# A change to a kernel

A Trainium2 kernel in raw Bass. Each change is traced through the code before it is run; then its result is given, and at the end why.

## The inputs

From the reference program:

~~~python
D_MODEL = 1024
BATCH = 1
SEQ = 1024
DEPTH = 1
MIX_WIDTH = D_MODEL
ATT_WIDTH = MIX_WIDTH // 2
SGU_WIDTH = MIX_WIDTH - ATT_WIDTH
DIFF_HEADS = 4
DIFF_HEAD_DIM = ATT_WIDTH // DIFF_HEADS // 2
DIFF_VALUE_DIM = 2 * DIFF_HEAD_DIM
ROPE_DIM = DIFF_HEAD_DIM // 4
ROPE_THETA = 500000.0
QBLOCK = 128
SGU_GROUPS = 4
SGU_GROUP_WIDTH = SGU_WIDTH // SGU_GROUPS
CHUNK = 128
Q_COLS = DIFF_HEADS * 2 * DIFF_HEAD_DIM
K_COLS = DIFF_HEADS * 2 * DIFF_HEAD_DIM
V_COLS = DIFF_HEADS * DIFF_VALUE_DIM
IN_COLS = Q_COLS + K_COLS + V_COLS + 2 * SGU_WIDTH
N_GROUPS = 4
EXPERTS_PER_GROUP = 8
N_EXPERTS = N_GROUPS * EXPERTS_PER_GROUP
TOP_K_IN_GROUP = 2
D_FF_EXPERT = D_MODEL // 2
RMS_EPS = 1e-6
NEG_INF = -1e30
kernel_name = "hymba_diffattn_sgu_hmoe_layer"
~~~

The reference program's inputs, by name, type and shape:

~~~text
x: float32 [1, 1024, 1024]
positions: int32 [1, 1024]
norm_mix_g: float32 [1, 1024]
w_in: float32 [1, 1024, 2560]
q_norm_g: float32 [1, 64]
k_norm_g: float32 [1, 64]
lambda_q1: float32 [1, 64]
lambda_k1: float32 [1, 64]
lambda_q2: float32 [1, 64]
lambda_k2: float32 [1, 64]
diff_out_norm_g: float32 [1, 128]
sgu_ln_g: float32 [1, 512]
sgu_ln_b: float32 [1, 512]
sgu_w: float32 [1, 4, 128, 128]
sgu_b: float32 [1, 4, 128]
sgu_out_norm_g: float32 [1, 4, 128]
w_out: float32 [1, 1024, 1024]
norm_ffn_g: float32 [1, 1024]
router_group_w: float32 [1, 1024, 4]
router_group_b: float32 [1, 4]
router_expert_w: float32 [1, 1024, 32]
router_expert_b: float32 [1, 32]
expert_w_gate: float32 [1, 32, 1024, 512]
expert_w_up: float32 [1, 32, 1024, 512]
expert_w_down: float32 [1, 32, 512, 1024]
~~~

## The kernel

This version passes the check below. Parts that the changes do not touch are left out, as marked.

~~~python
from contextlib import ExitStack
import numpy as np
import concourse.bass as bass
from concourse import mybir
ALU = mybir.AluOpType
ACT = mybir.ActivationFunctionType
AX = mybir.AxisListType
F32 = mybir.dt.float32
F32R = mybir.dt.float32r
BF16 = mybir.dt.bfloat16
I32 = mybir.dt.int32
P = 128
BANK = 512
KB = 1024
D = 1024
SEQ = 1024
T = SEQ // P
KD = D // P
H = 4
DH = 64
QK = 2 * H
ROPE = DH // 4
HALF = ROPE // 2
THETA = 500000.0
G = 4
WB = 512
NB_IN = 5
EPS = 1e-6
LAMBDA_INIT = 0.2
NEG = -1e30
NG, EG = 4, 8
NE = NG * EG
F = 512
OVER = 2 * SEQ // P - 1
NT = NE + OVER + 2
NTHR = SEQ // P - 1
ROUNDS = ((0, 2), (2, 6), (6, OVER))
EMPTY = 1 << 20
SV, SU, Q, K, V = range(5)
COLUMN = {Q: 0, K: 1, V: 2, SU: 3, SV: 4}
STEPS = NB_IN * KD
CHUNKS = 6
AHEAD = 5
CHUNK = 3 * D * F // CHUNKS // P
PROBS = 3
RAW, RING = 8, 4
def build(nc, x, positions, norm_mix_g, w_in, q_norm_g, k_norm_g, lambda_q1, lambda_k1, lambda_q2,
          lambda_k2, diff_out_norm_g, sgu_ln_g, sgu_ln_b, sgu_w, sgu_b, sgu_out_norm_g, w_out,
          norm_ffn_g, router_group_w, router_group_b, router_expert_w, router_expert_b,
          expert_w_gate, expert_w_up, expert_w_down, out):
    ctx = ExitStack()
    with ctx:
        hn2_dram = nc.dram_tensor("hn2_rows", [SEQ, D], F32).ap()
        y_dram = nc.dram_tensor("expert_rows", [2 * SEQ, D], F32).ap()
        base = -(-nc.sbuf_base // 64) * 64
        A = base + 31 * KB
        B = A + 64 * KB
        C = B + 80 * KB
        at_const = [base]
        def place(name, shape, dt, offset):
            return nc.alloc_sbuf_tensor_at(name, shape, dt, offset=offset)
        def const(name, shape, dt):
            size = int(np.prod(shape[1:])) * (2 if dt == BF16 else 4)
            t = place(name, shape, dt, at_const[0])
            at_const[0] += -(-size // 32) * 32
            assert at_const[0] <= A, name
            return t
        ident = const("ident", [P, P], F32)
        identb = const("identb", [P, P], BF16)
        causal = const("causal", [P, P], BF16)
        earlier = const("earlier", [P, P], BF16)
        onesb = const("onesb", [P, P], BF16)
        at_gmix = at_const[0]
        gmix = const("gmix", [P, D], F32)
        gffn = const("gffn", [P, D], F32)
        at_ln = at_const[0]
        lng = const("lng", [P, WB], F32)
        lnb = const("lnb", [P, WB], F32)
        gsgu = const("gsgu", [P, WB], F32)
        gatt = const("gatt", [P, P], F32)
        gq = const("gq", [P, DH], F32)
        gk = const("gk", [P, DH], F32)
        lam4 = const("lam4", [P, 4, DH], F32)
        lam = const("lam", [P, 8], F32)
        wsT = const("wsT", [P, G, P], F32)
        bs = const("bs", [P, G], F32)
        router = const("router", [P, KD, NG + NE], F32)
# ... lines 88 to 109 left out
        mixc = const("mixc", [P, H * T], F32)
        hn_hi = place("hn_hi", [P, KD, SEQ], F32R, A)
        hn_lo = place("hn_lo", [P, KD, SEQ], F32R, A + 32 * KB)
        qT = place("qT", [P, H, SEQ], F32, A)
        kT = place("kT", [P, H, SEQ], F32, A + 16 * KB)
# ... lines 115 to 127 left out
        xin = place("xin", [P, T, D], F32, B + 40 * KB)
        xs = place("xs", [P, 2, D], F32, B + 16 * KB)
        sq1 = place("sq1", [P, D], F32, B + 24 * KB)
        wsm = place("wsm", [P, G, P], F32, B + 32 * KB)
# ... lines 132 to 134 left out
        mix_lo = [place(f"mix_lo{i}", [P, KD, P], F32R, B + (16 * (1 - i) + 4) * KB) for i in range(2)]
        w_raw = place("w_raw", [P, RAW, WB], F32, C)
        w_hi = place("w_hi", [P, RING, WB], F32R, C + 16 * KB)
        w_lo = place("w_lo", [P, RING, WB], F32R, C + 24 * KB)
        wo_raw = place("wo_raw", [P, KD, D], F32, C)
        wo_lo = place("wo_lo", [P, KD, D], F32R, C)
        wo_hi = [place(f"wo_hi{kk}", [P, D], F32R, at + 4 * KB * (kk % n)) for kk, (at, n) in
                 enumerate(4 * [(A + 48 * KB, 4)] + 2 * [(B + 24 * KB, 2)] + 2 * [(B + 56 * KB, 2)])]
        ew_raw = place("ew_raw", [P, CHUNKS, CHUNK], F32, B)
# ... lines 144 to 152 left out
        R = A + 38 * KB
        at_r = [R]
        def scratch(name, shape, dt=F32):
            size = int(np.prod(shape[1:])) * (2 if dt == BF16 else 4)
            t = place(name, shape, dt, at_r[0])
            at_r[0] += -(-size // 32) * 32
            assert at_r[0] <= A + 48 * KB, name
            return t
        r8 = {n: scratch(n, [P, T]) for n in ("gmax", "gsum", "pgrp", "grank", "m1", "r1", "m2", "r2", "dm", "e2",
                                                "den", "gate1", "gate2")}
# ... lines 163 to 198 left out
        PS = [ctx.enter_context(nc.psum_tensor(f"ps{i}", [P, 2 * BANK], F32)) for i in range(4)]
        def bank(i):
            return PS[i // 2][:, BANK * (i % 2):BANK * (i % 2) + BANK]
        def q_bank(t):
            return bank(6 - 2 * (t % 2))
        def k_bank(t):
            return bank(7 - 2 * (t % 2))
        def sem(name):
            return ctx.enter_context(nc.semaphore(name))
        gmix_in, small_in, wo_in = sem("gmix_in"), sem("small_in"), sem("wo_in")
        hx_in = [sem(f"hx_in{t}") for t in range(T)]
        x_in = [sem(f"x_in{t}") for t in range(T)]
        w_in_sem = [sem(f"w_in{i}") for i in range(RAW)]
        dve_step, pool_step = sem("dve_step"), sem("pool_step")
        ws_out = sem("ws_out")
        made, sin_done, lam_exp, ws_masked, ws_turned, rope_arg, lam_dot = (
            sem(n) for n in ("made", "sin_done", "lam_exp", "ws_masked", "ws_turned", "rope_arg", "lam_dot"))
        ss_ready, xs_ready, x_turned, hn_hi_done, hn_lo_done = (
            sem(n) for n in ("ss_ready", "xs_ready", "x_turned", "hn_hi_done", "hn_lo_done"))
        w_hi_done, w_lo_done, w_used, acc_ready, acc_out = (
# ... lines 219 to 249 left out
        def w_slice(s):
            c = w_cols[s // KD]
            return w_in[0, (s % KD) * P:(s % KD + 1) * P, c * WB:(c + 1) * WB]
        def expert_chunk(e, c):
            w = (expert_w_gate, expert_w_up, expert_w_down)[c // 2]
            rows = w.shape[2] // 2
            return w[0, bass.ds(e, 1), (c % 2) * rows:(c % 2 + 1) * rows, :].rearrange("o (k p) n -> p (o k) n", p=P)
        def by_row(ew, c):
            return ew[:, c, :].rearrange("p (k n) -> p k n", n=F if c < 4 else D)
        SMALL = [(lng[:, :], sgu_ln_g.broadcast_to([P, WB])), (lnb[:, :], sgu_ln_b.broadcast_to([P, WB])),
# ... lines 260 to 272 left out
        def done_groups(u):
            return sum(-(-(w // H + 1) // 4) for w in range(u + 1))
        def more_tiles(engine, tile, first=0):
            for start, end in ROUNDS:
                e = engine.value_load(eidi[0:1, 0, start:start + 1], min_val=0, max_val=NE)
                with engine.If(e < NE):
                    with engine.Fori(first + start, first + end) as o:
                        e = engine.value_load(eidi[0:1, 0, bass.ds(o - first if first else o, 1)], min_val=0,
                                              max_val=NE)
                        with engine.If(e < NE):
                            tile(o)
# ... lines 284 to 289 left out
        def _(sp):
# ... lines 291 to 293 left out
            for s in range(STEPS):
# ... lines 295 to 297 left out
                if s >= RAW:
                    sp.wait_ge(w_lo_done, s - RAW + 1)
                sp.dma_start(w_raw[:, s % RAW, :], w_slice(s)).then_inc(w_in_sem[s % RAW], 16)
            sp.wait_ge(w_used, STEPS)
            sp.dma_start(wo_raw[:, :, :], w_out[0].rearrange("(k p) n -> p k n", p=P)).then_inc(wo_in, 16)
            sp.wait_ge(s_ready, 2 * H * T)
# ... lines 304 to 317 left out
            def load_more(o):
                weights = sp.value_load(eidi[0:1, 1, bass.ds(o, 1)], min_val=0, max_val=NE - 1)
                for c in range(CHUNKS):
                    sp.wait_ge(chunk_used, CHUNKS * (NE - 1) + CHUNKS * o + c + 1)
                    sp.dma_start(by_row(ew_raw, c), expert_chunk(weights, c)).then_inc(ew_in[c], 16)
# ... lines 323 to 331 left out
        def _(pool):
            steps = [0]
            def link(ins):
                steps[0] += 1
                ins.then_inc(pool_step, 1)
                pool.wait_ge(pool_step, steps[0])
            pool.memset(onesb[:, :], 1.0).then_inc(made, 1)
# ... lines 339 to 351 left out
            def rstd(dst, src, n):
                link(pool.tensor_scalar(dst, src, 1.0 / n, EPS, ALU.mult, ALU.add))
                return pool.tensor_tensor(dst, dst, half[:, 0:dst.shape[1]], ALU.pow)
            for t in range(T):
                pool.wait_ge(ss_ready, t + 1)
# ... lines 357 to 372 left out
            def rotate(n):
# ... lines 374 to 384 left out
                pool.wait_ge(pool_step, steps[0])
                pool.tensor_tensor(x1, rp[:, 0], rp[:, 1], ALU.subtract).then_inc(qk_done, 1)
                pool.tensor_tensor(x2, rp[:, 2], rp[:, 3], ALU.add).then_inc(qk_done, 1)
            pool.wait_ge(sin_done, 2)
# ... lines 389 to 395 left out
            rotate(2 * T - 1)
            for kk in range(KD):
                pool.wait_ge(wo_hi_done, kk + 1)
                pool.tensor_tensor(wo_lo[:, kk, :], wo_raw[:, kk, :], wo_hi[kk][:, :].bitcast(F32), ALU.subtract)\
                    .then_inc(wo_lo_done, 1)
            for i, (m, t) in enumerate(normed):
# ... lines 402 to 407 left out
                if m is su:
                    pool.tensor_tensor(su[:, t, :], su[:, t, :], gsgu[:, :], ALU.mult).then_inc(sg_done, 1)
                else:
                    pool.tensor_tensor(mt, mt, gatt[:, :].unsqueeze(1).broadcast_to([P, H, P]), ALU.mult)\
                        .then_inc(att_done, 1)
# ... lines 413 to 428 left out
            for c in range(AHEAD):
                pool.wait_ge(ew_hi_done, c + 1)
                pool.tensor_tensor(ew_lo[:, c, :], ew_raw[:, c, :], ew_hi[:, c, :].bitcast(F32), ALU.subtract)\
                    .then_inc(ew_lo_done, 1)
            pool.wait_ge(slots_ready, 1)
            last_token, last_row = pool.to_reg(SEQ - 1), pool.to_reg(2 * SEQ - 1)
            def fetch_rows(i, is_set, times):
                pool.tensor_copy(idx1[:, :], slots[:, bass.ds(i, 1), 0]).then_inc(is_set, 1)
                for b in range(2):
                    pool.wait_ge(hn2_out[b], 16 * T // 2)
                pool.wait_ge(is_set, times)
                pool.indirect_dma_start(
                    out=xg[:, :], out_offset=None, in_=hn2_dram,
                    in_offset=bass.IndirectOffsetOnAxis(ap=idx1[:, 0:1], axis=0),
                    bounds_check=last_token, oob_is_err=False).then_inc(rows_in, 16)
            def tile(n):
                pool.wait_ge(rows_turned, n + 1)
                pool.tensor_copy(idx2[:, :], slots[:, bass.ds(n - 1, 1), 1]).then_inc(idx2_set, 1)
                fetch_rows(n + 1, idx1_set, n)
                pool.wait_ge(slots_ready, 1)
                pool.wait_ge(ya_done, n)
                pool.wait_ge(yb_done, n)
                pool.wait_ge(idx2_set, n)
                pool.indirect_dma_start(
                    out=y_dram, out_offset=bass.IndirectOffsetOnAxis(ap=idx2[:, 0:1], axis=0),
                    in_=y[:, :], in_offset=None,
                    bounds_check=last_row, oob_is_err=False).then_inc(y_out, 16)
                pool.wait_ge(rows_in, 16 * n + 32)
                pool.wait_ge(y_out, 16 * n)
            fetch_rows(0, idx_first, 1)
            pool.wait_ge(rows_turned, 1)
            pool.wait_ge(rows_in, 16)
            fetch_rows(1, idx_first, 2)
            pool.wait_ge(rows_in, 32)
            with pool.Fori(1, NE + 1) as n:
                tile(n)
            pool.wait_ge(eid_ready, 2)
            more_tiles(pool, tile, NE + 1)
            pool.memset(idx2[:, :], 0).then_inc(moe_done, 1)
        @block.scalar
        def _(act):
            def copy(dst, src):
                return nc.scalar.activation(dst, src, ACT.Copy)
            def square_x(t):
                act.wait_ge(x_in[t], 16)
                if t:
                    act.wait_ge(ss_ready, t)
                nc.scalar.activation(sq1[:, :], xin[:, t, :], ACT.Square,
                                     accum_out=ss[:, t:t + 1]).then_inc(ss_ready, 1)
            def split_w(s):
                act.wait_ge(w_in_sem[s % RAW], 16 * (s // RAW + 1))
                if s >= RING:
                    act.wait_ge(w_used, s - RING + 1)
                copy(w_hi[:, s % RING, :], w_raw[:, s % RAW, :]).then_inc(w_hi_done, 1)
            for t in range(3):
                square_x(t)
            for t in range(T):
                if t + 3 < T:
                    square_x(t + 3)
                act.wait_ge(x_turned, t + 1)
                copy(hn_hi[:, :, P * t:P * t + P], PS[t % 2][:, :].rearrange("p (k n) -> p k n", n=P))\
                    .then_inc(hn_hi_done, 1)
            for s in range(RING):
                split_w(s)
            act.wait_ge(rope_arg, 2)
            nc.scalar.activation(sn[:, :, :], ang[:, 2], ACT.Sin).then_inc(sin_done, 1)
            nc.scalar.activation(cs[:, :, :], ang[:, 3], ACT.Sin).then_inc(sin_done, 1)
            act.wait_ge(lam_dot, 1)
            nc.scalar.activation(lam[:, 2:4], lam[:, 0:2], ACT.Exp).then_inc(lam_exp, 1)
            def evacuate(j):
                for t in range(T):
                    if t < T - 1:
                        act.wait_ge(acc_ready, (T - 1) * j + t + 1)
                    else:
                        act.wait_ge(w_used, KD * (j + 1))
                    dst = {SV: sv, SU: su, Q: q, K: k, V: v}[j]
                    nc.scalar.activation(dst[:, t, :], bank(t), ACT.Gelu if j in (SV, SU) else ACT.Copy)\
                        .then_inc(acc_out, 1)
            for s in range(STEPS):
                if s % KD == KD - 1:
                    evacuate(s // KD)
                if s + RING < STEPS:
                    split_w(s + RING)
            for t in range(T):
                act.wait_ge(qk_turned, 2 * t + 1)
                copy(qT[:, :, P * t:P * t + P], q_bank(t).rearrange("p (h n) -> p h n", n=P)).then_inc(qT_done, 1)
            def exponentials(u, m):
                n = u // H + 1
                act.wait_ge(max_done, 2 * u + m + 1)
                if u >= PROBS:
                    act.wait_ge(a_turned, done_groups(u - PROBS))
                nc.scalar.activation(prob[:, u % PROBS, m, 0:P * n], PS[(2 * u + m) % 3][:, 0:P * n], ACT.Exp,
                                     bias=nmax[:, 2 * u + m:2 * u + m + 1],
                                     accum_out=lsum[:, u, m:m + 1]).then_inc(exp_done, 1)
            def turned_out(u, group):
                w = min(4, u // H + 1 - 4 * group)
                act.wait_ge(a_turned, done_groups(u - 1) + group + 1)
                if u >= 2:
                    act.wait_ge(o_ready, u - 1)
                copy(probT[:, u % 2, 4 * group:4 * group + w, :],
                     bank(6)[:, 0:P * w].rearrange("p (k n) -> p k n", n=P)).then_inc(aT_done, 1)
            def sum_squares(i):
                m, t = normed[i]
                if m is su:
                    act.wait_ge(sg_gated, 2 * G if t >= T // 2 else G)
                else:
                    act.wait_ge(o_done, H * (t + 1))
                act.wait_ge(inv_done, max(2 * T, 2 * T + i - 1))
                for g in range(H):
                    nc.scalar.activation(sq[:, i % 2, P * g:P * g + P], m[:, t, P * g:P * g + P], ACT.Square,
                                         accum_out=sums[:, i % 2, g:g + 1]).then_inc(sums_done, 1)
            def upper_mixed(t):
                act.wait_ge(mix_turned, t + 1)
                copy(mix_hi[t % 2][:, :, :], PS[0][:, :].rearrange("p (k n) -> p k n", n=P))\
                    .then_inc(mix_hi_done, 1)
            act.wait_ge(wo_in, 16)
            exponentials(0, 0)
            exponentials(0, 1)
            for u in range(H * T):
                if u + 1 < H * T:
                    exponentials(u + 1, 0)
                else:
                    upper_mixed(0)
                turned_out(u, 0)
# ... lines 553 to 556 left out
                if u < KD:
                    copy(wo_hi[u][:, :], wo_raw[:, u, :]).then_inc(wo_hi_done, 1)
                if u in norm_at:
                    sum_squares(list(norm_at).index(u))
            sum_squares(2 * T - 1)
            def second_norm(t):
                act.wait_ge(h_ready, 2 * t + 2)
                if t:
                    act.wait_ge(ss2_ready, t)
                nc.scalar.activation(sq2[:, :], h[:, t, :], ACT.Square,
                                     accum_out=ss2[:, t:t + 1]).then_inc(ss2_ready, 1)
            def norm_out(t):
                act.wait_ge(hn2_ready, t + 1)
                act.dma_start(hn2_dram[P * t:P * t + P, :], hn2[:, t % 2, :]).then_inc(hn2_out[t % 2], 16)
                act.wait_ge(h_turned, t + 1)
                if t:
                    act.wait_ge(logits, t)
                copy(hnT2[:, :, :], PS[1][:, :].rearrange("p (k n) -> p k n", n=P)).then_inc(hT_done, 1)
            for t in range(T + 1):
                if t:
# ... lines 577 to 581 left out
            def split_chunks(i, chunks):
                for c in chunks:
                    act.wait_ge(ew_in[c], 16 * i + 16)
                    copy(ew_hi[:, c, :], ew_raw[:, c, :]).then_inc(ew_hi_done, 1)
            def turn_rows(i):
                act.wait_ge(rows_turned, i + 1)
                copy(xT_hi[:, :, :], PS[1][:, :].rearrange("p (k n) -> p k n", n=P)).then_inc(xT_hi_done, 1)
            def tile(i, ahead):
                act.wait_ge(chunk_used, CHUNKS * i + 2)
                nc.scalar.activation(gact[:, :], bank(0), ACT.Silu).then_inc(silu_done, 1)
                split_chunks(i, range(AHEAD, CHUNKS))
                act.wait_ge(hid_turned, i + 1)
                copy(actT_hi[:, :, :], bank(4).rearrange("p (k n) -> p k n", n=P)).then_inc(actT_hi_done, 1)
                turn_rows(i + 1)
                if ahead:
                    split_chunks(i + 1, range(AHEAD - 1))
                act.wait_ge(chunk_used, CHUNKS * i + CHUNKS)
                act.wait_ge(idx2_set, i + 1)
                copy(y[:, 0:BANK], bank(6)).then_inc(ya_done, 1)
                if ahead:
                    split_chunks(i + 1, range(AHEAD - 1, AHEAD))
            act.wait_ge(mixed, 2 * T)
            split_chunks(0, range(AHEAD))
            act.wait_ge(gd_ready, 1)
            nc.scalar.activation(gexp[:, :, :], gd[:, :, :], ACT.Exp).then_inc(gexp_done, 1)
            act.wait_ge(dm_ready, 1)
            nc.scalar.activation(r8["e2"][:, :], r8["dm"][:, :], ACT.Exp).then_inc(e2_done, 1)
            turn_rows(0)
            with act.Fori(0, NE - 1) as i:
                tile(i, True)
            tile(NE - 1, False)
            act.wait_ge(eid_ready, 2)
            def one_more(o):
                split_chunks(o + NE, range(AHEAD))
                tile(o + NE, False)
            more_tiles(act, one_more)
        @block.vector
        def _(dve):
            steps = [0]
            def link(ins):
                steps[0] += 1
                ins.then_inc(dve_step, 1)
                dve.wait_ge(dve_step, steps[0])
            def residual(t, b):
                if b == 0:
                    dve.wait_ge(hx_in[t], 16)
                dve.wait_ge(mixed, 2 * t + b + 1)
                dst = h[:, t, BANK * b:BANK * b + BANK]
                dve.tensor_tensor(dst, bank(4 + b), dst, ALU.add).then_inc(h_ready, 1)
            def take_logits(t):
                dve.wait_ge(logits, t + 1)
                dve.tensor_tensor(lg[:, t, :], bank(6 + t % 2)[:, 0:NG + NE], rbias[:, :], ALU.add).then_inc(lg_done, 1)
            dve.wait_ge(gmix_in, 16)
            def scale_x(t):
                dve.wait_ge(rs_ready, t + 1)
                if t >= 2:
                    dve.wait_ge(x_turned, t - 1)
                dve.scalar_tensor_tensor(out=xs[:, t % 2, :], in0=xin[:, t, :], scalar=rs[:, t:t + 1],
                                         in1=gmix[:, :], op0=ALU.mult, op1=ALU.mult).then_inc(xs_ready, 1)
            def lower(dst, turned, hi, t):
                return dve.tensor_tensor(dst[:, :, P * t:P * t + P],
                                         turned.rearrange("p (k n) -> p k n", n=P),
                                         hi[:, :, P * t:P * t + P].bitcast(F32), ALU.subtract)
            scale_x(0)
            for t in range(T):
                if t + 1 < T:
                    scale_x(t + 1)
                dve.wait_ge(hn_hi_done, t + 1)
                lower(hn_lo, PS[t % 2][:, :], hn_hi, t).then_inc(hn_lo_done, 1)
            def split_w(s):
                dve.wait_ge(w_hi_done, s + 1)
                dve.tensor_tensor(w_lo[:, s % RING, :], w_raw[:, s % RAW, :], w_hi[:, s % RING, :].bitcast(F32),
                                  ALU.subtract).then_inc(w_lo_done, 1)
            for s in range(RING):
                split_w(s)
            dve.wait_ge(small_in, 16 * len(SMALL))
            link(dve.tensor_copy(posf[:, :], posi[:, :]))
            for i in range(HALF):
                link(dve.tensor_scalar(ang[:, 0, :, i], posf[:, :], float(np.float32(THETA ** (-2.0 * i / ROPE))), None,
                                       ALU.mult))
            a0, turns, a2, a3 = (ang[:, i] for i in range(4))
            ROUND = 1.5 * 2.0 ** 23
            T1, T2 = 6.28125, 0.001934051513671875
            T3 = 2 * np.pi - T1 - T2
            link(dve.tensor_scalar(turns, a0, 1 / (2 * np.pi), None, ALU.mult))
            link(dve.tensor_scalar(turns, turns, ROUND, None, ALU.add))
            link(dve.tensor_scalar(turns, turns, ROUND, None, ALU.subtract))
            for c in (T1, T2, float(np.float32(T3))):
                link(dve.scalar_tensor_tensor(out=a0, in0=turns, scalar=-c, in1=a0, op0=ALU.mult, op1=ALU.add))
            LIM = 3.1415925
            dve.tensor_scalar(a2, a0, LIM, -LIM, ALU.min, ALU.max).then_inc(rope_arg, 1)
            link(dve.tensor_scalar(turns, a0, np.pi / 2, None, ALU.is_gt))
            link(dve.tensor_scalar(a3, a0, np.pi / 2, None, ALU.add))
            link(dve.scalar_tensor_tensor(out=a3, in0=turns, scalar=-2 * np.pi, in1=a3, op0=ALU.mult, op1=ALU.add))
            dve.tensor_scalar(a3, a3, LIM, -LIM, ALU.min, ALU.max).then_inc(rope_arg, 1)
            link(dve.tensor_tensor(lam4[:, 0:2, :], lam4[:, 0:2, :], lam4[:, 2:4, :], ALU.mult))
            dve.reduce_sum(lam[:, 0:2], lam4[:, 0:2, :], AX.X).then_inc(lam_dot, 1)
            dve.wait_ge(lam_exp, 1)
            link(dve.tensor_tensor(lam[:, 4:5], lam[:, 3:4], lam[:, 2:3], ALU.subtract))
            link(dve.tensor_scalar(lam[:, 5:6], lam[:, 4:5], -LAMBDA_INIT, None, ALU.add))
            dve.wait_ge(ws_turned, 1)
            dve.tensor_copy(wsT[:, :, :], bank(7).rearrange("p (g n) -> p g n", n=P)).then_inc(ws_out, 1)
            def layer_norm(t):
                dve.wait_ge(acc_out, T * SV + t + 1)
                if t:
                    dve.wait_ge(mv_ready, t)
                link(dve.bn_stats(stat[:, :], sv[:, t, :]))
                dve.bn_aggr(mv[:, t, :], stat[:, :]).then_inc(mv_ready, 1)
            def item(n):
                return (q, k)[n // T][:, n % T, :].rearrange("p (g d) -> p g d", d=DH)
            def norm_sums(n):
                dve.wait_ge(acc_out, T * Q + n + 1)
                if n >= 2:
                    dve.wait_ge(inv_done, n - 1)
                if n:
                    dve.wait_ge(sums_done, n)
                link(dve.tensor_tensor(sq[:, 0, :], item(n), item(n), ALU.mult))
                dve.reduce_sum(sums[:, n % 2, :], sq[:, 0, :].rearrange("p (g d) -> p g d", d=DH), AX.X)\
                    .then_inc(sums_done, 1)
            def scale(n):
                dve.wait_ge(inv_done, n + 1)
                link(dve.tensor_tensor(item(n), item(n), inv[:, n % 2, :].unsqueeze(2).broadcast_to([P, QK, DH]),
                                       ALU.mult))
                dve.tensor_tensor(item(n), item(n), (gq, gk)[n // T][:, :].unsqueeze(1).broadcast_to([P, QK, DH]),
                                  ALU.mult).then_inc(scaled, 1)
            dve.wait_ge(consts_done, 2)
            for s in range(STEPS):
                j, t = s // KD, s % KD
                if s + RING < STEPS:
                    split_w(s + RING)
                if j == SV + 1:
                    layer_norm(t)
# ... lines 714 to 730 left out
            def maximum(u, m):
                n = u // H + 1
                dve.wait_ge(s_ready, 2 * u + m + 1)
                dve.tensor_reduce(nmax[:, 2 * u + m:2 * u + m + 1], PS[(2 * u + m) % 3][:, 0:P * n], AX.X, ALU.max,
                                  negate=True).then_inc(max_done, 1)
            def combine(u):
                n = u // H + 1
                dve.wait_ge(exp_done, 2 * u + 2)
                link(dve.reciprocal(linv[:, u, :], lsum[:, u, :]))
                link(dve.scalar_tensor_tensor(out=mixc[:, u:u + 1], in0=lsum[:, u, 0:1], scalar=lam[:, 5:6],
                                              in1=linv[:, u, 1:2], op0=ALU.mult, op1=ALU.mult))
                dve.scalar_tensor_tensor(out=prob[:, u % PROBS, 0, 0:P * n], in0=prob[:, u % PROBS, 1, 0:P * n],
                                         scalar=mixc[:, u:u + 1], in1=prob[:, u % PROBS, 0, 0:P * n],
                                         op0=ALU.mult, op1=ALU.add).then_inc(a_ready, 1)
            def head_out(u):
                t, hd = u // H, u % H
                dve.wait_ge(o_ready, u + 1)
                dve.tensor_scalar(att[:, t, P * hd:P * hd + P], bank(7)[:, 0:P], linv[:, u, 0:1], None, ALU.mult)\
                    .then_inc(o_done, 1)
            def lower_mixed(t):
                dve.wait_ge(mix_hi_done, t + 1)
                dve.tensor_tensor(mix_lo[t % 2][:, :, :], PS[0][:, :].rearrange("p (k n) -> p k n", n=P),
                                  mix_hi[t % 2][:, :, :].bitcast(F32), ALU.subtract).then_inc(mix_lo_done, 1)
            maximum(0, 0)
            maximum(0, 1)
# ... lines 756 to 768 left out
            def second_norm(t):
                dve.wait_ge(rs2_ready, t + 1)
                if t >= 2:
                    dve.wait_ge(hn2_out[t % 2], 16 * (t // 2))
                    dve.wait_ge(h_turned, t - 1)
                dve.scalar_tensor_tensor(out=hn2[:, t % 2, :], in0=h[:, t, :], scalar=rs2[:, t:t + 1],
                                         in1=gffn[:, :], op0=ALU.mult, op1=ALU.mult).then_inc(hn2_ready, 1)
# ... lines 776 to 790 left out
            def over(m, shape):
                return m.unsqueeze(2).broadcast_to(shape)
            gs, es = [P, T, NG], [P, T, NE]
            link(dve.tensor_reduce(R8["gmax"], lg[:, :, 0:NG], AX.X, ALU.max))
            dve.tensor_tensor(gd[:, :, :], lg[:, :, 0:NG], over(R8["gmax"], gs), ALU.subtract).then_inc(gd_ready, 1)
            dve.wait_ge(gd_ready, 1)
            link(dve.scalar_tensor_tensor(out=grk[:, :, :], in0=gd[:, :, :], scalar=0.0,
# ... lines 798 to 814 left out
            dve.tensor_tensor(cnt[:, :, :], oh1[:, :, :], oh2[:, :, :], ALU.add).then_inc(cnt_ready, 1)
            dve.tensor_tensor(R8["dm"], R8["m2"], R8["m1"], ALU.subtract).then_inc(dm_ready, 1)
            dve.wait_ge(counted, 1)
            link(dve.tensor_copy(total[:, :], bank(7)[:, 0:NE]))
# ... lines 819 to 828 left out
            all_over = before
            link(dve.tensor_tensor(offs[:, :], all_over, nover[:, :], ALU.subtract))
            link(dve.tensor_tensor(offs[:, :], offs[:, :], ecol, ALU.subtract))
            link(dve.tensor_scalar(offs[:, :], offs[:, :], float(NE - 1), float(P), ALU.add, ALU.mult))
            pos = bank(6)[:, 0:T * NE].rearrange("p (t e) -> p t e", e=NE)
# ... lines 834 to 879 left out
            def split_chunks(i, chunks):
                for c in chunks:
                    dve.wait_ge(ew_hi_done, CHUNKS * i + c + 1)
                    dve.tensor_tensor(ew_lo[:, c, :], ew_raw[:, c, :], ew_hi[:, c, :].bitcast(F32), ALU.subtract)\
                        .then_inc(ew_lo_done, 1)
            def turn_rows(i):
                dve.wait_ge(xT_hi_done, i + 1)
                dve.tensor_tensor(xT_lo[:, :, :], PS[1][:, :].rearrange("p (k n) -> p k n", n=P),
                                  xT_hi[:, :, :].bitcast(F32), ALU.subtract).then_inc(xT_lo_done, 1)
            def tile(i, ahead):
                split_chunks(i, range(AHEAD, CHUNKS))
                dve.wait_ge(chunk_used, CHUNKS * i + 4)
                dve.wait_ge(silu_done, i + 1)
                dve.tensor_tensor(hid[:, :], bank(1), gact[:, :], ALU.mult).then_inc(hid_done, 1)
                dve.wait_ge(actT_hi_done, i + 1)
                dve.tensor_tensor(actT_lo[:, :, :], bank(4).rearrange("p (k n) -> p k n", n=P),
                                  actT_hi[:, :, :].bitcast(F32), ALU.subtract).then_inc(actT_lo_done, 1)
                turn_rows(i + 1)
                if ahead:
                    split_chunks(i + 1, range(AHEAD - 1))
                dve.wait_ge(chunk_used, CHUNKS * i + CHUNKS)
                dve.wait_ge(idx2_set, i + 1)
                dve.tensor_copy(y[:, BANK:], bank(7)).then_inc(yb_done, 1)
                if ahead:
                    split_chunks(i + 1, range(AHEAD - 1, AHEAD))
            turn_rows(0)
            with dve.Fori(0, NE - 1) as i:
                tile(i, True)
            tile(NE - 1, False)
            def one_more(o):
                split_chunks(o + NE, range(AHEAD))
                tile(o + NE, False)
            more_tiles(dve, one_more)
            for t in range(T):
                dve.wait_ge(yin_sem[t], 16)
                dve.scalar_tensor_tensor(out=h[:, t, :], in0=yin[:, t, 0, :], scalar=r8["gate1"][:, t:t + 1],
                                         in1=h[:, t, :], op0=ALU.mult, op1=ALU.add).then_inc(h1_done, 1)
                dve.wait_ge(h1_done, t + 1)
                dve.scalar_tensor_tensor(out=h[:, t, :], in0=yin[:, t, 1, :], scalar=r8["gate2"][:, t:t + 1],
                                         in1=h[:, t, :], op0=ALU.mult, op1=ALU.add).then_inc(h2_done, 1)
        @block.tensor
        def _(pe):
            pe.wait_ge(made, 5)
            def turn(dst, src, n=KD):
                for b in range(n):
                    ins = pe.transpose(dst[:, P * b:P * b + P], src[:, P * b:P * b + P], ident[:, :])
                return ins
            for t in range(T):
                pe.wait_ge(xs_ready, t + 1)
                if t >= 2:
                    pe.wait_ge(hn_lo_done, t - 1)
                turn(PS[t % 2][:, :], xs[:, t % 2, :]).then_inc(x_turned, 1)
            pe.wait_ge(ws_masked, 1)
            for g in range(G):
                ins = pe.transpose(bank(7)[:, P * g:P * g + P], wsm[:, g, :], ident[:, :])
            ins.then_inc(ws_turned, 1)
            pe.wait_ge(hn_lo_done, T)
            def project(s, hi, lo):
                j, kk = s // KD, s % KD
                pe.wait_ge(w_lo_done, s + 1)
                for t in range(T):
                    if kk == 0 and j:
                        pe.wait_ge(acc_out, T * (j - 1) + t + 1)
                    if s == 0 and t == 7:
                        pe.wait_ge(ws_out, 1)
                    rows = slice(P * t, P * t + P)
                    w = w_hi[:, s % RING, :]
                    pe.matmul(bank(t), lo[:, kk, rows], w, start=(kk == 0), stop=False)
                    pe.matmul(bank(t), hi[:, kk, rows], w_lo[:, s % RING, :], start=False, stop=False)
                    ins = pe.matmul(bank(t), hi[:, kk, rows], w, start=False, stop=(kk == KD - 1))
                    if kk == KD - 1 and t < T - 1:
                        ins.then_inc(acc_ready, 1)
                ins.then_inc(w_used, 1)
            for s in range(STEPS):
                project(s, hn_hi, hn_lo)
            pe.wait_ge(sv_done, T)
            for i in range(2 * G):
                c0, g = T // 2 * (i // G), i % G
                if i < 6:
                    pe.wait_ge(acc_out, T * (NB_IN - 1) + i + 1)
                else:
                    pe.wait_ge(sg_gated, i - 5)
                pe.matmul(bank(i % 6).rearrange("p (c d) -> p c d", d=P), wsT[:, g, :],
                          sv[:, c0:c0 + T // 2, P * g:P * g + P], start=True, stop=True).then_inc(sg_ready, 1)
            pe.wait_ge(acc_out, NB_IN * T)
            for t in range(T):
                pe.wait_ge(qk_done, 2 * (T + t + 1))
                if t == 1:
                    pe.wait_ge(sg_gated, 6)
                if t >= 2:
                    pe.wait_ge(qT_done, t - 1)
                    pe.wait_ge(kT_done, t - 1)
                turn(q_bank(t), q[:, t, :], H).then_inc(qk_turned, 1)
                turn(k_bank(t), k[:, t, :], H).then_inc(qk_turned, 1)
            pe.wait_ge(qT_done, T)
            pe.wait_ge(kT_done, T)
            pe.wait_ge(sg_gated, 2 * G)
            def scores(u, m):
                t, hd, w = u // H, u % H, 2 * u + m
                n = P * (t + 1)
                if w >= 3:
                    pe.wait_ge(exp_done, w - 2)
                half = slice(DH * m, DH * m + DH)
                for c0 in range(0, n, BANK):
                    c1 = min(n, c0 + BANK)
                    pe.matmul(PS[w % 3][:, c0:c1], qT[half, hd, P * t:P * t + P], kT[half, hd, c0:c1],
                              start=True, stop=(c1 < n))
                pe.matmul(PS[w % 3][:, n - P:n], identb[:, :], causal[:, :], start=False, stop=True)\
                    .then_inc(s_ready, 1)
            def turn_weights(u, group):
                pe.wait_ge(a_ready, u + 1)
                before = done_groups(u - 1) + group
                if before:
                    pe.wait_ge(aT_done, before)
                turn(bank(6), prob[:, u % PROBS, 0, BANK * group:], min(4, u // H + 1 - 4 * group))\
                    .then_inc(a_turned, 1)
            def values(u):
                n, hd = u // H + 1, u % H
                if u:
                    pe.wait_ge(o_done, u)
                pe.wait_ge(aT_done, done_groups(u))
                for b in range(n):
                    ins = pe.matmul(bank(7)[:, 0:P], probT[:, u % 2, b, :], v[:, b, P * hd:P * hd + P],
                                    start=(b == 0), stop=(b == n - 1))
                ins.then_inc(o_ready, 1)
            def product(dst, hi, lo, w_hi, w_lo, first, last):
                pe.matmul(dst, hi, w_hi, start=first, stop=False)
                pe.matmul(dst, hi, w_lo, start=False, stop=False)
                return pe.matmul(dst, lo, w_hi, start=False, stop=last)
            def turn_mixed(t):
                pe.wait_ge(att_done, t + 1)
                pe.wait_ge(sg_done, t + 1)
                if t:
                    pe.wait_ge(mix_lo_done, t)
                turn(PS[0][:, 0:BANK], att[:, t, :], H)
                turn(PS[0][:, BANK:], su[:, t, :], G).then_inc(mix_turned, 1)
            def project_out(t, b):
                pe.wait_ge(mix_lo_done, t + 1)
                if t:
                    pe.wait_ge(h_ready, 2 * t - 1 + b)
                cols = slice(BANK * b, BANK * b + BANK)
                for kk in range(KD):
                    ins = product(bank(4 + b), mix_hi[t % 2][:, kk, :], mix_lo[t % 2][:, kk, :], wo_hi[kk][:, cols],
                                  wo_lo[:, kk, cols], kk == 0, kk == KD - 1)
                ins.then_inc(mixed, 1)
            for u in range(2):
                for m in range(2):
# ... lines 1027 to 1041 left out
            def turn_normed(t):
                pe.wait_ge(hn2_ready, t + 1)
                if t:
                    pe.wait_ge(hT_done, t)
                turn(PS[1][:, :], hn2[:, t % 2, :]).then_inc(h_turned, 1)
            def router_logits(t):
                pe.wait_ge(hT_done, t + 1)
                if t == 0:
                    pe.wait_ge(o_done, H * T)
                if t >= 2:
                    pe.wait_ge(lg_done, t - 1)
                for b in range(KD):
                    ins = pe.matmul(bank(6 + t % 2)[:, 0:NG + NE], hnT2[:, b, :], router[:, b, :],
                                    start=(b == 0), stop=(b == KD - 1))
                ins.then_inc(logits, 1)
            for t in range(T + 1):
                if t + 1 < T:
# ... lines 1059 to 1068 left out
            flat = cnt[:, :, :].rearrange("p t e -> p (t e)")
            pe.matmul(bank(6)[:, 0:T * NE], earlier[:, :], flat, start=True, stop=False)
            for t in range(T):
                if t + 1 < T:
                    later = [P, T - 1 - t, NE]
                    pe.matmul(bank(6)[:, NE * (t + 1):NE * T].rearrange("p (t e) -> p t e", e=NE), onesb[:, :],
                              cnt[:, t:t + 1, :].broadcast_to(later), start=False, stop=(t == T - 2))
                ins = pe.matmul(bank(7)[:, 0:NE], onesb[:, :], cnt[:, t, :], start=(t == 0), stop=(t == T - 1))
            ins.then_inc(counted, 1)
            pe.wait_ge(hot_ready, 3)
            for ct in range(2 * T):
                ins = pe.matmul(bank(5)[:, 0:2 * NT], hot_row[:, ct, :],
                                entries[:, ct, :, :].rearrange("p v n -> p (v n)"), start=(ct == 0),
                                stop=(ct == 2 * T - 1))
            ins.then_inc(table_ready, 1)
            def turn_rows(i, part):
                if part == 0:
                    pe.wait_ge(rows_in, 16 * i + 16)
                cols = slice(BANK * part, BANK * part + BANK)
                ins = turn(PS[1][:, cols], xg[:, cols], KD // 2)
                if part:
                    ins.then_inc(rows_turned, 1)
            def tile(i):
                pe.wait_ge(xT_lo_done, i + 1)
                for side in range(2):
                    for kk in range(KD):
                        c, row = 2 * side + kk // (KD // 2), kk % (KD // 2)
                        if row == 0:
                            pe.wait_ge(ew_lo_done, CHUNKS * i + c + 1)
                        ins = product(bank(side), xT_hi[:, kk, :], xT_lo[:, kk, :], by_row(ew_hi, c)[:, row, :],
                                      by_row(ew_lo, c)[:, row, :], kk == 0, kk == KD - 1)
                        if row == KD // 2 - 1:
                            ins.then_inc(chunk_used, 1)
                turn_rows(i + 1, 0)
                pe.wait_ge(hid_done, i + 1)
                turn(bank(4), hid[:, :], F // P).then_inc(hid_turned, 1)
                turn_rows(i + 1, 1)
                pe.wait_ge(actT_hi_done, i + 1)
                for kk in range(F // P):
                    c, row = 4 + kk // 2, kk % 2
                    if row == 0:
                        pe.wait_ge(ew_lo_done, CHUNKS * i + c + 1)
                    for b in range(2):
                        cols = slice(BANK * b, BANK * b + BANK)
                        for w in (ew_hi, ew_lo):
                            pe.matmul(bank(6 + b), actT_hi[:, kk, :], by_row(w, c)[:, row, cols],
                                      start=(kk == 0 and w is ew_hi), stop=False)
                pe.wait_ge(actT_lo_done, i + 1)
                for kk in range(F // P):
                    for b in range(2):
                        ins = pe.matmul(bank(6 + b), actT_lo[:, kk, :],
                                        by_row(ew_hi, 4 + kk // 2)[:, kk % 2, BANK * b:BANK * b + BANK],
                                        start=False, stop=(kk == F // P - 1))
                    if kk % 2:
                        ins.then_inc(chunk_used, 1)
            pe.wait_ge(lg_done, T)
            pe.wait_ge(slots_ready, 1)
# ... lines 1126 to 1131 left out
_INS = ["x", "positions", "norm_mix_g", "w_in", "q_norm_g", "k_norm_g", "lambda_q1", "lambda_k1", "lambda_q2",
# ... lines 1133 to 1135 left out
def kernel(**inputs):
# ... lines 1137 to 1142 left out
    for name in _INS:
        a = _np.ascontiguousarray(inputs[name])
        arrays[f"in_{name}"] = a
        args.append(nc.dram_tensor(f"in_{name}", a.shape, _mybir.dt.from_np(a.dtype), kind="ExternalInput").ap())
    args.append(nc.dram_tensor("out_0", (1, SEQ, D), F32, kind="ExternalOutput").ap())
# ... lines 1148 to 1151 left out
~~~

## The check

Each version is built for the chip and then run in the instruction-level simulator with its race detector on. The run must end, and the outputs must be finite and agree with the reference within bounds. A version can fail by a data race, a semaphore race, a deadlock, NaN or inf, wrong values, a read of memory that it has not written, or a refusal by the build. The simulator fills memory that was never written with NaN and refuses most reads of bytes that still belong to an earlier tile.

## Change 1, to the kernel above

~~~diff
--- before.py
+++ after.py
@@ -42,6 +42,7 @@
 CHUNKS = 6
 AHEAD = 5
 CHUNK = 3 * D * F // CHUNKS // P
+EARLY = 4
 PROBS = 3
 RAW, RING = 8, 4
 def build(nc, x, positions, norm_mix_g, w_in, q_norm_g, k_norm_g, lambda_q1, lambda_k1, lambda_q2,
@@ -486,10 +487,10 @@
                 if t + 3 < T:
                     square_x(t + 3)
                 act.wait_ge(x_turned, t + 1)
-                copy(hn_hi[:, :, P * t:P * t + P], PS[t % 2][:, :].rearrange("p (k n) -> p k n", n=P))\
+                copy(hn_hi[:, :, P * t:P * t + P], PS[2 + t % 2][:, :].rearrange("p (k n) -> p k n", n=P))\
                     .then_inc(hn_hi_done, 1)
-            for s in range(RING):
-                split_w(s)
+                if 0 <= t - EARLY + 1 < RING:
+                    split_w(t - EARLY + 1)
             act.wait_ge(rope_arg, 2)
             nc.scalar.activation(sn[:, :, :], ang[:, 2], ACT.Sin).then_inc(sin_done, 1)
             nc.scalar.activation(cs[:, :, :], ang[:, 3], ACT.Sin).then_inc(sin_done, 1)
@@ -642,18 +643,18 @@
                 return dve.tensor_tensor(dst[:, :, P * t:P * t + P],
                                          turned.rearrange("p (k n) -> p k n", n=P),
                                          hi[:, :, P * t:P * t + P].bitcast(F32), ALU.subtract)
-            scale_x(0)
-            for t in range(T):
-                if t + 1 < T:
-                    scale_x(t + 1)
-                dve.wait_ge(hn_hi_done, t + 1)
-                lower(hn_lo, PS[t % 2][:, :], hn_hi, t).then_inc(hn_lo_done, 1)
             def split_w(s):
                 dve.wait_ge(w_hi_done, s + 1)
                 dve.tensor_tensor(w_lo[:, s % RING, :], w_raw[:, s % RAW, :], w_hi[:, s % RING, :].bitcast(F32),
                                   ALU.subtract).then_inc(w_lo_done, 1)
-            for s in range(RING):
-                split_w(s)
+            scale_x(0)
+            for t in range(T):
+                if t + 1 < T:
+                    scale_x(t + 1)
+                dve.wait_ge(hn_hi_done, t + 1)
+                lower(hn_lo, PS[2 + t % 2][:, :], hn_hi, t).then_inc(hn_lo_done, 1)
+                if 0 <= t - EARLY + 1 < RING:
+                    split_w(t - EARLY + 1)
             dve.wait_ge(small_in, 16 * len(SMALL))
             link(dve.tensor_copy(posf[:, :], posi[:, :]))
             for i in range(HALF):
@@ -924,34 +925,38 @@
                 for b in range(n):
                     ins = pe.transpose(dst[:, P * b:P * b + P], src[:, P * b:P * b + P], ident[:, :])
                 return ins
+            def project(s, t):
+                j, kk = s // KD, s % KD
+                if kk == 0 and j:
+                    pe.wait_ge(acc_out, T * (j - 1) + t + 1)
+                rows = slice(P * t, P * t + P)
+                w = w_hi[:, s % RING, :]
+                pe.matmul(bank(t), hn_lo[:, kk, rows], w, start=(kk == 0), stop=False)
+                pe.matmul(bank(t), hn_hi[:, kk, rows], w_lo[:, s % RING, :], start=False, stop=False)
+                return pe.matmul(bank(t), hn_hi[:, kk, rows], w, start=False, stop=(kk == KD - 1))
             for t in range(T):
                 pe.wait_ge(xs_ready, t + 1)
                 if t >= 2:
                     pe.wait_ge(hn_lo_done, t - 1)
-                turn(PS[t % 2][:, :], xs[:, t % 2, :]).then_inc(x_turned, 1)
+                turn(PS[2 + t % 2][:, :], xs[:, t % 2, :]).then_inc(x_turned, 1)
+                if t >= EARLY:
+                    for s in range(RING):
+                        pe.wait_ge(w_lo_done, s + 1)
+                        project(s, t - EARLY)
             pe.wait_ge(ws_masked, 1)
+            pe.wait_ge(hn_lo_done, T)
             for g in range(G):
                 ins = pe.transpose(bank(7)[:, P * g:P * g + P], wsm[:, g, :], ident[:, :])
             ins.then_inc(ws_turned, 1)
-            pe.wait_ge(hn_lo_done, T)
-            def project(s, hi, lo):
-                j, kk = s // KD, s % KD
+            for s in range(STEPS):
                 pe.wait_ge(w_lo_done, s + 1)
-                for t in range(T):
-                    if kk == 0 and j:
-                        pe.wait_ge(acc_out, T * (j - 1) + t + 1)
+                for t in range(EARLY if s < RING else 0, T):
                     if s == 0 and t == 7:
                         pe.wait_ge(ws_out, 1)
-                    rows = slice(P * t, P * t + P)
-                    w = w_hi[:, s % RING, :]
-                    pe.matmul(bank(t), lo[:, kk, rows], w, start=(kk == 0), stop=False)
-                    pe.matmul(bank(t), hi[:, kk, rows], w_lo[:, s % RING, :], start=False, stop=False)
-                    ins = pe.matmul(bank(t), hi[:, kk, rows], w, start=False, stop=(kk == KD - 1))
-                    if kk == KD - 1 and t < T - 1:
+                    ins = project(s, t)
+                    if s % KD == KD - 1 and t < T - 1:
                         ins.then_inc(acc_ready, 1)
                 ins.then_inc(w_used, 1)
-            for s in range(STEPS):
-                project(s, hn_hi, hn_lo)
             pe.wait_ge(sv_done, T)
             for i in range(2 * G):
                 c0, g = T // 2 * (i // G), i % G
~~~

### Trace

1. The diff, hunk by hunk.
   - Constants: adds `EARLY = 4`.
   - ACT first loop: `copy(hn_hi...)` reads `PS[2 + t % 2]` instead of `PS[t % 2]`. The block `for s in range(RING): split_w(s)` moves into the loop as `split_w(t - EARLY + 1)`. It touches `w_raw`, `w_hi`, `w_hi_done`.
   - DVE: the definition of `split_w` moves up, `lower` reads `PS[2 + t % 2]`, and the `split_w` calls move into the loop. It touches `w_lo`, `w_lo_done`, `hn_lo_done`.
   - PE: `project(s, t)` becomes one tile of one step, and the turns write `PS[2 + t % 2]`. For `t >= EARLY`, projections of steps 0 to 3 for tile `t - 4` are issued between turns. The wait `hn_lo_done, T` moves ahead of the `wsm` transposes, and the main loop skips tiles 0 to 3 for `s < RING`.

2. The bank move. `PS[i]` spans banks 2i and 2i+1, so `PS[2]` is banks 4 and 5 and `PS[3]` is banks 6 and 7. Turns at even t write 4 and 5, and at odd t write 6 and 7. Early projections write `bank(t - 4)`, which is banks 0 to 3. Do the two sets meet? They are disjoint, and the PSUM page of the Trainium skill makes hazards a matter of bank and quadrant, so ACT and DVE reading banks 4 to 7 do not collide with PE writing 0 to 3.

3. Reuse of the turned banks. At t = 2 PE waits `hn_lo_done, 1`, so DVE has finished tile 0 out of `PS[2]`, and ACT's earlier read is covered because `lower` waits `hn_hi_done, t + 1`. At t = 7 it waits 6, which covers tile 5 in `PS[3]`. Ordered.

4. Operands of the early projection. At t = 4 it reads rows of tile 0 of `hn_hi` and `hn_lo`, and `hn_lo_done >= 3` has been waited on. At t = 7 it reads tile 3 with `hn_lo_done >= 6`. Writers are done in both cases. `start=(kk == 0)` is true at s = 0 for each bank, and steps 1 to 3 accumulate in the same bank, so the zero region is opened once per bank. The weights are guarded by `pe.wait_ge(w_lo_done, s + 1)`; whether that wait can be met at this place is the next matter.

5. Where do the increments of `w_lo_done` come from? The only visible one is in DVE's `split_w`, one per step: four from the first loop and the rest from `split_w(s + RING)` in the later step loop. The total is RING + (STEPS - RING) = STEPS, matching `w_lo_done, s + 1` for s up to STEPS - 1. That total leaves no extra increment for an omitted line to supply.

6. Placement of the DVE splits. With `0 <= t - EARLY + 1 < RING`, t = 3 runs `split_w(0)`, t = 4 runs `split_w(1)`, t = 5 runs `split_w(2)`, t = 6 runs `split_w(3)`. Each comes after that trip's `dve.wait_ge(hn_hi_done, t + 1)` and `lower`. ACT has the same placement, each split after `act.wait_ge(x_turned, t + 1)` and the copy. So `w_lo_done` reaches 1 in trip 3, 2 in trip 4, 3 in trip 5 and 4 in trip 6.

7. Run PE through trips 0 to 3. Trip 0 turns on `xs_ready >= 1`, and so on. After trip 3, `x_turned` is 4. ACT copies tile 3 and does `split_w(0)`, needing `w_in_sem[0] >= 16`. DVE lowers tile 3 and does `split_w(0)`, making `w_lo_done` 1. No cycle so far.

8. PE trip 4. It waits `xs_ready, 5` and `hn_lo_done, 3`. `scale_x(4)` runs in DVE trip 3 and waits `x_turned, 3`, so `xs_ready` reaches 5. The turn brings `x_turned` to 5. Then the inner loop runs over all of `range(RING)`:
   - s = 0 waits `w_lo_done, 1`: met by step 7.
   - s = 1 waits `w_lo_done, 2`: ACT trip 4 needs `x_turned, 5`, which is set. DVE trip 4 issues `scale_x(5)` (needs `x_turned, 4`), then `lower` for tile 4, then `split_w(1)`. Met.
   - s = 2 waits `w_lo_done, 3`, which is DVE trip 5's `split_w(2)`.

9. Can DVE trip 5 get that far? It runs `scale_x(6)`, which waits `rs_ready, 7` and `x_turned, 5`; the latter is met. It then waits `hn_hi_done, 6`. That is ACT's copy of tile 5, guarded by `act.wait_ge(x_turned, 6)`. The sixth `x_turned` comes from `turn(PS[2 + t % 2]...)` at PE trip 5, which stands after the whole inner loop of trip 4 in PE's stream.

10. Could PE issue the turn of trip 5 past the blocked wait? The tensor engine page of the Trainium skill allows only LDWEIGHTS to be pulled ahead and keeps matmuls in program order. A transpose is a matmul, and the wait sits in PE's own stream ahead of it. It is not reached.

11. Could ACT reach `split_w(2)` another way? ACT sits at trip 5 on `x_turned, 6`, and its later `split_w(s + RING)` calls come after the loop. `w_hi_done` therefore stays at 2, and DVE's `split_w(2)` would need `w_hi_done >= 3` even if DVE passed its own wait. Both feeders are closed by the same missing turn.

12. The cycle: PE trip 4 at s = 2 needs `w_lo_done` 3; DVE trip 5 needs `hn_hi_done` 6; ACT trip 5 needs `x_turned` 6; PE trip 5 needs PE trip 4 finished. DMA timing does not enter, since every link is a wait on an instruction that can never be issued. The omitted Pool lines feed only `rs_ready` in these trips, as far as the printed waits show.

13. Remaining places, briefly.
   - `wsm` transposes into bank 7 after `hn_lo_done, T`: tile 7's readers of `PS[3]` are finished.
   - `ws_out` is still waited on before the first matmul of tile 7 into bank 7.
   - `w_used` is incremented once per step, after tile 7, in the main loop. Early reads of the four weight slots precede it on PE, so slot reuse stays ordered.
   - `acc_ready` is still seven per block, since the last step of each block is s = 7, 15 and so on, which covers tiles 0 to 6.
   - `acc_out` waits apply only for j > 0, which the early steps never have.

14. Weighing. Banks, operands and counts hold. The wait of step 8 cannot be met on any schedule, and it comes long before any output is written. The forecast is that the run stops with PE waiting on `w_lo_done` for 3, ACT on `x_turned` for 6 and DVE on `hn_hi_done` for 6. No race is met in what runs before that.

Verdict before the run: it deadlocks (chance of passing: 2 in 100).

### Result

The version deadlocked.

~~~text
DeadlockException: Deadlock detected!
simulate(): machine quiescent with 41 timeline(s) still parked — deadlock:
  core 0 I-1553: parked on SemWait { wait: SyncWait { sync_type: semaphore, id: 139, ant_name: Some("x_turned"), wait_mode: sem_ge_imm, wait_value: Some(6), wait_reg: None }, receive_overhead_ns: 8 }
  core 0 I-229: parked on SemWait { wait: SyncWait { sync_type: semaphore, id: 143, ant_name: Some("w_lo_done"), wait_mode: sem_ge_imm, wait_value: Some(3), wait_reg: None }, receive_overhead_ns: 0 }
  core 0 I-2615: parked on SemWait { wait: SyncWait { sync_type: semaphore, id: 140, ant_name: Some("hn_hi_done"), wait_mode: sem_ge_imm, wait_value: Some(6), wait_reg: None }, receive_overhead_ns: 7 }
[cut]
~~~

## Trying a fix

Step 12 found it: PE I-229 waits `w_lo_done` for 3, ACT I-1553 `x_turned` for 6, DVE I-2615 `hn_hi_done` for 6; the message is cut there. All four splits must follow only turns preceding PE trip 4, so both engines' splits move to trip `EARLY - 1`.

~~~diff
--- before.py
+++ after.py
@@ -490,6 +490,7 @@
                 copy(hn_hi[:, :, P * t:P * t + P], PS[2 + t % 2][:, :].rearrange("p (k n) -> p k n", n=P))\
                     .then_inc(hn_hi_done, 1)
-                if 0 <= t - EARLY + 1 < RING:
-                    split_w(t - EARLY + 1)
+                if t == EARLY - 1:
+                    for s in range(RING):
+                        split_w(s)
             act.wait_ge(rope_arg, 2)
             nc.scalar.activation(sn[:, :, :], ang[:, 2], ACT.Sin).then_inc(sin_done, 1)
@@ -654,6 +655,7 @@
                 dve.wait_ge(hn_hi_done, t + 1)
                 lower(hn_lo, PS[2 + t % 2][:, :], hn_hi, t).then_inc(hn_lo_done, 1)
-                if 0 <= t - EARLY + 1 < RING:
-                    split_w(t - EARLY + 1)
+                if t == EARLY - 1:
+                    for s in range(RING):
+                        split_w(s)
             dve.wait_ge(small_in, 16 * len(SMALL))
             link(dve.tensor_copy(posf[:, :], posi[:, :]))
~~~

PE trip 3 raises `x_turned` to 4, which lets ACT and DVE finish trip 3 with all four splits; `w_lo_done` reaches 4 before PE needs it in trip 4. The totals stay four per engine, and slots 0 to 3 are still fresh. The risk is a left-out SP line that holds early `w_raw` loads behind later turns. Likely there is none, and banks and later waits appear sound. Chance of passing: 88 in 100.

The patched version passed the check.

The run confirms the cure; nothing ran on a chip. The early projections and bank move stay; the spread of splits over trips 3 to 6 goes. Neither hunk was tested alone. "PE I-229" is unproven: SP at s = 10 also waits `w_lo_done` for 3. "only turns preceding PE trip 4" is false: trip 4's own turn comes before its waits. That no SP line holds early loads was a guess.

## Why change 1 failed

A wait may count only on increments whose own conditions need nothing that the waiting engine issues later. Here PE's trip 4 wants four splits, so each must need no turn beyond trip 4's own. The earlier kernel projected only after all eight turns. A chip would hang too (not run): the Trainium skill's page "Debugging Trainium Hangs" lists unsatisfiable semaphore waits as a cause.

The trace in hindsight. The forecast before the run was right, and steps 8 to 10 decided it; they hold. Step 12's cycle does not rest on the left-out Pool lines that it mentions: in the message DVE waits on `hn_hi_done` for 6, so it had passed `rs_ready` for 7. The trace did not follow SP, whose wait at s = 10 is for the same count of `w_lo_done`; that is a victim, not a link of the cycle. The patched version keeps the bank move and the early projections and passed, so step 13's counts held in that run.

To carry over. When work is interleaved into a producer's loop, check for each wait in a trip that its increments come from trips that need nothing the waiting engine issues later; here one trip took four splits while the suppliers gave one per trip.
